# A change to a kernel

A Trainium2 kernel in raw Bass. Each change is traced through the code before it is run; then its result is given, and at the end why.

## The inputs

From the reference program:

~~~python
D_MODEL = 1024
BATCH = 1
SEQ = 256
DEPTH = 1
GRID_W = 64
CTX_LEN = 256
D_MIX = D_MODEL
GLA_WIDTH = D_MIX // 2
GLA_HEADS = 4
GLA_DV = GLA_WIDTH // GLA_HEADS
GLA_DK = GLA_DV // 2
GLA_QK = GLA_HEADS * GLA_DK
GATE_RANK = 16
GATE_NORMALIZER = 16.0
CHUNK = 64
CONV_WIDTH = D_MIX - GLA_WIDTH
CONV_K = 3
N_EXPERTS = 32
TOP_K = 4
D_FF = D_MODEL
SWIGLU_LIMIT = 7.0
SWIGLU_ALPHA = 1.702
MOE_BLOCK = 256
EPS = 1e-6
Q_END = GLA_QK
K_END = Q_END + GLA_QK
V_END = K_END + GLA_WIDTH
R_END = V_END + GLA_WIDTH
AF_END = R_END + GATE_RANK
AB_END = AF_END + GATE_RANK
B_END = AB_END + CONV_WIDTH
C_END = B_END + CONV_WIDTH
PROJ_WIDTH = C_END + CONV_WIDTH
PROJ_SPLITS = (Q_END, K_END, V_END, R_END, AF_END, AB_END, B_END, C_END)
kernel_name = 'hybrid_gla_shortconv_moe_dit'
_drawn_inputs = setup_inputs
def setup_inputs(seed: int = 0) -> dict:
    key = jax.random.key(seed)
    ks = jax.random.split(key, 23)
    def nrm(k, shape, scale):
        return jax.random.normal(k, shape, jnp.float32) * scale
    return {
        'x': nrm(ks[0], (BATCH, SEQ, D_MODEL), 1.0),
        'c': nrm(ks[1], (BATCH, D_MODEL), 1.0),
        'ctx': nrm(ks[2], (BATCH, CTX_LEN, D_MODEL), 1.0),
        'c_ctx': nrm(ks[3], (D_MODEL,), 1.0),
        'w_ada': nrm(ks[4], (DEPTH, D_MODEL, 6 * D_MODEL), D_MODEL ** -0.5),
        'b_ada': nrm(ks[5], (DEPTH, 6 * D_MODEL), 0.01),
        'norm1_w': 1.0 + nrm(ks[6], (DEPTH, D_MODEL), 0.02),
        'w_in': nrm(ks[7], (DEPTH, D_MODEL, PROJ_WIDTH), D_MODEL ** -0.5),
        'a_up_f': nrm(ks[8], (DEPTH, GATE_RANK, GLA_QK), GATE_RANK ** -0.5),
        'a_bias_f': nrm(ks[9], (DEPTH, GLA_QK), 0.5),
        'a_up_b': nrm(ks[10], (DEPTH, GATE_RANK, GLA_QK), GATE_RANK ** -0.5),
        'a_bias_b': nrm(ks[11], (DEPTH, GLA_QK), 0.5),
        'gla_norm_w': 1.0 + nrm(ks[12], (DEPTH, GLA_DV), 0.02),
        'conv_w': nrm(ks[13], (DEPTH, CONV_K, CONV_WIDTH), CONV_K ** -0.5),
        'w_out': nrm(ks[14], (DEPTH, D_MIX, D_MODEL), D_MIX ** -0.5),
        'norm2_w': 1.0 + nrm(ks[15], (DEPTH, D_MODEL), 0.02),
        'router_w': nrm(ks[16], (DEPTH, D_MODEL, N_EXPERTS), D_MODEL ** -0.5),
        'router_b': nrm(ks[17], (DEPTH, N_EXPERTS), 0.01),
        'w_gu': nrm(ks[18], (DEPTH, N_EXPERTS, D_MODEL, 2 * D_FF), D_MODEL ** -0.5),
        'b_gu': nrm(ks[19], (DEPTH, N_EXPERTS, 2 * D_FF), 0.01),
        'w_dn': nrm(ks[20], (DEPTH, N_EXPERTS, D_FF, D_MODEL), D_FF ** -0.5),
        'b_dn': nrm(ks[21], (DEPTH, N_EXPERTS, D_MODEL), 0.01),
        'final_norm_w': 1.0 + nrm(ks[22], (D_MODEL,), 0.02),
    }
def setup_inputs(seed=0):
    import zlib
    import numpy as np
    out = dict(_drawn_inputs(seed))
    spreads = {}
    factors = {'gla_norm_w': 10.329,
     'router_b': 11.22,
     'b_gu': 8.0,
     'b_dn': 29.017,
     'final_norm_w': 24.199,
     'norm2_w': 2.675}
    for name, (base, spread) in spreads.items():
        noise = np.random.default_rng([zlib.crc32(name.encode()), seed]).standard_normal(out[name].shape)
        drawn = base * np.exp(spread * noise) if base else spread * noise
        out[name] = jnp.asarray(drawn.astype(out[name].dtype))
    for name, factor in factors.items():
        out[name] = (out[name] * factor).astype(out[name].dtype)
    return out
~~~

## The kernel

This version passes the check below. Parts that the changes do not touch are left out, as marked.

~~~python
from contextlib import ExitStack
import concourse.bass as bass
from concourse import mybir
F32 = mybir.dt.float32
F32R = mybir.dt.float32r
BF16 = mybir.dt.bfloat16
I32 = mybir.dt.int32
U32 = mybir.dt.uint32
ALU = mybir.AluOpType
ACT = mybir.ActivationFunctionType
AX = mybir.AxisListType
P = 128
D = 1024
KC = D // P
NT = 512
SEQ = 256
GRID_W = 64
HEADS, DK, DV = 4, 64, 128
QK = HEADS * DK
GLA_W = HEADS * DV
CONV_W = D - GLA_W
RANK = 16
CH = 64
NCH = SEQ // CH
E = 32
TOPK = 4
FF = D
LIMIT, ALPHA, EPS = 7.0, 1.702, 1e-6
GATE_NORM = 16.0
Q0, V0, R0 = 0, 2 * QK, 2 * QK + GLA_W
AF0 = R0 + GLA_W
B0 = AF0 + 2 * RANK
C0, X0 = B0 + CONV_W, B0 + 2 * CONV_W
TOK = 64
ITEMS = E + (SEQ * TOPK - E) // TOK
GROUP = 4
GROUPS = -(-ITEMS // GROUP)
ICOLS = GROUPS * GROUP + 1
SLOTS = 6
GU, DN = 4, 2
SPLIT = 6
PIECE = SPLIT // 2
HI_BUFS = 3
WHOLE = KC - SPLIT
ADA = [("ada", NT * n) for n in range(12)]
HEAD_TILES = (ADA[0:5] + [("in", Q0)] + ADA[5:7] + [("in", V0)] + ADA[7:9] + [("in", R0), ("in", C0), ADA[9]]
              + [("in", X0), ("in", B0), ADA[10], ("out", 0), ("out", NT), ADA[11]])
NHEAD = len(HEAD_TILES)
FIRST_SLOT = (-NHEAD) % SLOTS
def head_slot(t):
    return (t + FIRST_SLOT) % SLOTS
def head_nth(t):
    return sum(head_slot(u) == head_slot(t) for u in range(t))
LAST_JOB = [f"ada{col // NT}" if what == "ada" else
            {("in", Q0): "qk3", ("in", V0): "v3", ("in", R0): "r1", ("in", C0): "c1", ("in", X0): "x1",
             ("in", B0): "b1", ("out", 0): "wo01", ("out", NT): "wo11"}[what, col] for what, col in HEAD_TILES]
HEAD_USES = [sum(head_slot(t) == j for t in range(NHEAD)) for j in range(SLOTS)]
JOBS = {}
BANK_USES = [0] * 8
def add_job(name, bank):
    JOBS[name] = (bank, BANK_USES[bank])
    BANK_USES[bank] += 1
# ... lines 63 to 66 left out
    def job(name, banks):
        n = turn.get(banks, 0)
        turn[banks] = n + 1
        add_job(name, banks[n % len(banks)])
# ... lines 71 to 74 left out
        for half in range(2):
# ... lines 76 to 97 left out
        for half in range(2):
# ... lines 99 to 114 left out
    for half in range(2):
# ... lines 116 to 119 left out
        for half in range(2):
# ... lines 121 to 128 left out
def hybrid_layer(nc, x, c, ctx_tok, c_ctx, w_ada, b_ada, norm1_w, w_in, a_up_f, a_bias_f, a_up_b, a_bias_b,
# ... lines 130 to 132 left out
    with ExitStack() as stack:
        base = (nc.sbuf_base + 63) // 64 * 64
        cursor = [base]
        def at(name, shape, dt=F32, offset=None):
            n = 4
            for s in shape[1:]:
                n *= s
            if dt == BF16:
                n //= 2
            n = (n + 31) // 32 * 32
            o = cursor[0] if offset is None else offset
            if offset is None:
                cursor[0] += n
            return nc.alloc_sbuf_tensor_at(name, shape, dt, offset=o)
# ... lines 147 to 162 left out
        eps_col = at("eps_col", [P, 1])
# ... lines 164 to 198 left out
        ada_bias = at("ada_bias", [P, 2, NT])
# ... lines 200 to 205 left out
        up_blk = at("up_blk", [2 * RANK, 2 * QK])
        a_bias = at("a_bias", [P, 2 * QK])
# ... lines 208 to 217 left out
        glan_bc = at("glan_bc", [P, DV], offset=g2_at + 2048)
        w_aa = at("w_aa", [P, KC, 2 * RANK], offset=g2_at + 2560)
# ... lines 220 to 222 left out
        sums = at("sums", [P, 16])
        rstd = at("rstd", [P, 16])
# ... lines 225 to 229 left out
        r_rows = at("r_rows", [P, 2, GLA_W], offset=h1_at)
        qk_rows = at("qk_rows", [P, 2, 2 * QK], offset=h1_at + 4096)
# ... lines 232 to 237 left out
        o_sq = at("o_sq", [P, 2, GLA_W], offset=hnT_at + 12288)
# ... lines 239 to 276 left out
        bank = [stack.enter_context(nc.psum_tensor(f"bank{b}", [P, NT], F32)) for b in range(8)]
# ... lines 278 to 281 left out
        def sem(name):
            return stack.enter_context(nc.semaphore(name))
        def sems(name, n):
            return [sem(f"{name}{i}") for i in range(n)]
# ... lines 286 to 289 left out
        l_c, l_x, l_norm, l_aa, l_up, l_abias, l_glan, l_conv = (
            sem(f"load_{n}") for n in ("c", "x", "norm", "aa", "up", "abias", "glan", "conv"))
        l_bias4, l_bias = sem("load_ada_bias4"), sems("load_ada_bias", 2)
        l_xres, l_norm2, l_router, l_bgu, l_bdn, l_fin, stored = (
            sem(n) for n in ("load_xres", "load_norm2", "load_router", "load_bgu", "load_bdn", "load_fin", "stored"))
# ... lines 295 to 302 left out
        z_step, e_step, ln_step, la_ready = (sem(n) for n in ("z_step", "exp_step", "ln_step", "la_ready"))
        k_ready, bx, qd_ready = sem("k_end_ready"), sem("b_exp"), sem("qk_decayed")
        conv_step, yconv, st_step, sc_zero = (
            sem(n) for n in ("conv_step", "y_conv", "state_step", "scores_zeroed"))
        o_step, o_sum, o_root, r_sig, r_silu, y_ready = (
            sem(n) for n in ("o_step", "o_sum", "o_root", "r_sigmoid", "r_silu", "y_rows"))
        h1_ready, h_sq, h_root, h_step, hn2_ready = (
            sem(n) for n in ("h1_ready", "h_sq", "h_root", "h_step", "hn2_ready"))
        rt, rt_exp, rt_sel, rt_pos, rt_own, rt_T, tab_ready, it_ready = (
            sem(n) for n in ("route_step", "route_exp", "selected", "positions", "owners", "routeT_ready",
# ... lines 313 to 325 left out
        def await_bank(eng, name):
            b, n = JOBS[name]
            if n:
                eng.wait_ge(read[b], n)
            return bank[b]
        def await_job(eng, name):
            b, n = JOBS[name]
            eng.wait_ge(full[b], n + 1)
            return bank[b]
        def after_job(eng, name):
            b, n = JOBS[name]
            eng.wait_ge(full[b], n + 1)
        def filled(ins, name):
            ins.then_inc(full[JOBS[name][0]], 1)
        def was_read(ins, name):
            ins.then_inc(read[JOBS[name][0]], 1)
        def after_read(eng, name):
            b, n = JOBS[name]
            eng.wait_ge(read[b], n + 1)
        def tok(g):
            return lambda k: hnT[:, g // 2, k, (g % 2) * P:(g % 2 + 1) * P]
        block = stack.enter_context(nc.Block())
        @block.sync
        def _(sp):
            source = {"ada": w_ada[0], "in": w_in[0], "out": w_out[0]}
            sp.dma_start(c_rows[0:KC, :], c[0].rearrange("(k p) -> k p", p=P)).then_inc(l_c, 16)
            sp.dma_start(c_rows[KC:2 * KC, :], c_ctx.rearrange("(k p) -> k p", p=P)).then_inc(l_c, 16)
            for t, (what, col) in enumerate(HEAD_TILES):
                j, n = head_slot(t), head_nth(t)
                if n:
                    after_job(sp, LAST_JOB[t - SLOTS])
                sp.dma_start(ring[:, j], source[what].rearrange("(k p) n -> p k n", p=P)[:, :, col:col + NT])\
                    .then_inc(landed[j], 16)
                if t in (1, 2):
                    half, src = t - 1, (x, ctx_tok)[t - 1]
                    sp.dma_start(x_mix[half * 64:half * 64 + 64], src[0].rearrange("(m p) n -> p m n", p=64))\
                        .then_inc(l_x, 16)
            for j in range(SLOTS):
                after_job(sp, LAST_JOB[NHEAD - SLOTS + j])
                w, col = (w_gu, NT * j) if j < GU else (w_dn, NT * (j - GU))
                sp.dma_start(ring[:, j], w[0, 0].rearrange("(k p) n -> p k n", p=P)[:, :, col:col + NT])\
                    .then_inc(landed[j], 16)
            sp.wait_ge(tab_ready, 1)
            n_items = sp.value_load(table[0:1, ICOLS:ICOLS + 1], min_val=1, max_val=ITEMS)
# ... lines 370 to 381 left out
            for j in range(SLOTS):
                sp.wait_ge(used[j], n_items + 1)
            sp.dma_start(fin_n[:, :], final_norm_w.partition_broadcast(P)).then_inc(l_fin, 16)
            for t in range(2):
                sp.wait_ge(f_step, 10 + 2 * t)
# ... lines 387 to 389 left out
        def _(pool):
            def made(ins, name=None):
                step[0] += 1
                ins.then_inc(pool_step, 1)
                pool.wait_ge(pool_step, step[0])
                if name:
                    at_step[name] = step[0]
            def select(view, op, base_, pattern, mult, fill):
                return pool.affine_select(out=view, in_=view, compare_op=op, fill=fill, base=base_,
                                          pattern=pattern, channel_multiplier=mult)
            made(pool.memset(ident[:, :], 0.0))
            made(pool.memset(ones[:, :], 1.0))
            made(pool.memset(eps_col[:, :], EPS))
            made(pool.memset(one_col[:, :], 1.0))
            made(select(ident[:, :], ALU.not_equal, 0, [[-1, P]], 1, 1.0), "ident")
            pool.dma_start(ada_bias4[:, :, :].rearrange("p t n -> p (t n)"), b_ada[0, 0:4 * NT].partition_broadcast(P))\
                .then_inc(l_bias4, 16)
            pool.dma_start(norm_bc[:, :], norm1_w[0].partition_broadcast(P)).then_inc(l_norm, 16)
            for t in (4, 5):
                pool.dma_start(ada_bias[:, t % 2, :], b_ada[0, t * NT:(t + 1) * NT].partition_broadcast(P))\
                    .then_inc(l_bias[t % 2], 16)
            pool.dma_start(w_aa[:, :, :], w_in[0].rearrange("(k p) n -> p k n", p=P)[:, :, AF0:AF0 + 2 * RANK])\
                .then_inc(l_aa, 16)
            made(pool.memset(up_blk[:, :], 0.0))
            pool.dma_start(up_blk[0:RANK, 0:QK], a_up_f[0]).then_inc(l_up, 16)
            pool.dma_start(up_blk[RANK:2 * RANK, QK:2 * QK], a_up_b[0]).then_inc(l_up, 16)
            pool.dma_start(a_bias[:, 0:QK], a_bias_f[0].partition_broadcast(P)).then_inc(l_abias, 16)
            pool.dma_start(a_bias[:, QK:2 * QK], a_bias_b[0].partition_broadcast(P)).then_inc(l_abias, 16)
            pool.dma_start(glan_bc[:, :], gla_norm_w[0].partition_broadcast(P)).then_inc(l_glan, 16)
            for m in (up_to, beyond):
                made(pool.memset(m[:, :, :], 1.0 / GATE_NORM))
            made(pool.memset(in_chunk[:, :], 0.0))
            made(select(up_to[:, 0, :], ALU.is_ge, 0, [[1, P]], -1, 0.0))
            made(select(up_to[:, 1, :], ALU.is_ge, 0, [[-1, P]], 1, 0.0))
            made(select(beyond[:, 0, :], ALU.is_gt, 0, [[-1, P]], 1, 0.0))
            made(select(beyond[:, 1, :], ALU.is_gt, 0, [[1, P]], -1, 0.0))
            for m in (up_to, beyond):
                made(pool.memset(m[0:CH, :, CH:P], 0.0))
                made(pool.memset(m[CH:P, :, 0:CH], 0.0))
            made(pool.memset(in_chunk[0:CH, 0:1], 1.0 / GATE_NORM))
            made(pool.memset(in_chunk[CH:P, 1:2], 1.0 / GATE_NORM))
            made(pool.iota(slot_no[:, :, :], pattern=[[0, 2], [1, TOK]], base=1, channel_multiplier=0,
                      allow_small_or_imprecise_dtypes=True))
            made(pool.memset(fold[:, :], 0.0))
            for half in range(2):
                rows = fold[half * TOK:(half + 1) * TOK, :]
                made(select(rows, ALU.not_equal, 0, [[-1, TOK]], 1, 1.0), "scan")
            with nc.allow_non_contiguous_dma(reason="conv taps, by channel"):
                for tap in range(3):
                    pool.dma_start(conv_k[:, tap, :], conv_w[0, tap].rearrange("(f p) -> p f", p=P))\
                        .then_inc(l_conv, 16)
            pool.wait_ge(mod_ready, 1)
            pool.dma_start(norm_bc[:, :], norm2_w[0].partition_broadcast(P)).then_inc(l_norm2, 16)
            pool.wait_ge(z_step, 4)
            made(pool.memset(keep[:, :, :, :], 1.0))
            for half in range(2):
                rows = keep[half * CH:(half + 1) * CH]
                made(select(rows[:, :, 0, :], ALU.is_ge, 0, [[0, HEADS], [1, CH]], -1, 0.0))
                made(select(rows[:, :, 1, :], ALU.is_ge, 0, [[0, HEADS], [-1, CH]], 1, 0.0), "keep")
            for t in range(6, 12):
                pool.wait_ge(ada_used, t - 1)
                pool.dma_start(ada_bias[:, t % 2, :], b_ada[0, t * NT:(t + 1) * NT].partition_broadcast(P))\
                    .then_inc(l_bias[t % 2], 16)
                if t == 10:
                    pool.wait_ge(y_ready, 2)
                    pool.dma_start(h1[:, :, :], x[0].rearrange("(t p) n -> p t n", p=P)).then_inc(l_xres, 16)
                    after_job(pool, "yT1")
                    pool.dma_start(bgu_rows[:, :], b_gu[0]).then_inc(l_bgu, 16)
            pool.dma_start(r_w[:, :, :], router_w[0].rearrange("(k p) e -> p k e", p=P)).then_inc(l_router, 16)
            pool.dma_start(r_b[:, :], router_b[0].partition_broadcast(P)).then_inc(l_router, 16)
            exact = dict(allow_small_or_imprecise_dtypes=True)
            made(pool.iota(e_no[:, :], pattern=[[1, E]], base=0, channel_multiplier=0, **exact))
# ... lines 462 to 468 left out
            made(select(tri[:, :], ALU.is_ge, 0, [[1, P]], -1, 0.0), "tables")
            after_job(pool, "h2T11")
            pool.wait_ge(part_r, 2)
            pool.dma_start(bdn_rows[:, :], b_dn[0]).then_inc(l_bdn, 16)
        @block.scalar
        def _(act):
            def copy(o, i):
                return act.activation(o, i, ACT.Copy)
            act.wait_ge(l_c, 32)
            act.activation(c_sig[:, :], c_rows[:, :], ACT.Sigmoid).then_inc(c_sigd, 1)
            act.wait_ge(l_x, 32)
            for m in range(4):
                act.activation(hnT[:, 0, 4 * (m % 2):4 * (m % 2) + 4, :], x_mix[:, m, :].rearrange("p (a b) -> p a b", a=4),
                               ACT.Square, accum_out=sums[:, m:m + 1]).then_inc(sq_done, 1)
                act.wait_ge(sq_done, m + 1)
            act.wait_ge(pool_step, at_step["ident"])
            act.activation(rstd[:, 0:4], sums[:, 0:4], ACT.Sqrt, bias=eps_col[:, 0:1], scale=1.0 / D)\
                .then_inc(rs_sqrt, 1)
            for m in range(4):
                for half in range(2):
                    ps = await_job(act, f"hnT{m}{half}")
                    src = ps[:, :].rearrange("p (k s t) -> p s k t", k=4, s=2)
                    for s in range(2):
                        ins = copy(hnT[:, s, 4 * half:4 * half + 4, m * 64:(m + 1) * 64], src[:, s])
                        if s:
                            was_read(ins, f"hnT{m}{half}")
            ps = await_job(act, "aa")
            was_read(copy(aT[:, :], ps[0:2 * RANK, :]), "aa")
            for g in range(4):
                ps = await_job(act, f"qk{g}")
                if g < 2:
                    was_read(copy(qk_rows[:, g, :], ps[:, :]), f"qk{g}")
                else:
                    was_read(copy(k_ctx[:, g - 2, :], ps[:, 0:QK]), f"qk{g}")
            for g in range(4):
                act.wait_ge(z_step, 4 + g + 1)
                act.activation(la[:, g, :], la[:, g, :], ACT.Exp).then_inc(e_step, 1)
            for g in range(4):
                act.wait_ge(e_step, g + 1)
                act.activation(la[:, g, :], la[:, g, :], ACT.Ln, bias=one_col[:, 0:1]).then_inc(ln_step, 1)
            for g in range(4):
                ps = await_job(act, f"v{g}")
# ... lines 511 to 517 left out
            for t in range(2):
                ps = await_job(act, f"bT{t}")
                src = ps[:, :].rearrange("p (d t) -> p d t", d=4)
                if t == 0:
                    act.wait_ge(full[JOBS["bT1"][0]], JOBS["bT1"][1] + 1)
                act.activation(q_dec[:, :, t * P:(t + 1) * P], src, ACT.Exp).then_inc(bx, 1)
                was_read(act.activation(k_inv[:, :, t * P:(t + 1) * P], src, ACT.Exp, scale=-1.0), f"bT{t}")
            for t in range(2):
                ps = await_job(act, f"r{t}")
                was_read(copy(r_rows[:, t, :], ps[:, :]), f"r{t}")
            for half in range(2):
                ps = await_job(act, f"c{half}")
                was_read(copy(conv_u[:, 2 * half:2 * half + 2, :], ps[:, :].rearrange("p (f t) -> p f t", f=2)),
                         f"c{half}")
            for t in range(2):
                ps = await_job(act, f"oi{t}")
                if t == 0:
                    act.wait_ge(yconv, 2)
                was_read(copy(o_rows[:, t, :], ps[:, :]), f"oi{t}")
            act.wait_ge(o_sum, 2)
            act.activation(rstd[:, 4:12], sums[:, 4:12], ACT.Sqrt, bias=eps_col[:, 0:1], scale=1.0 / DV)\
                .then_inc(o_root, 1)
            for t in range(2):
                act.activation(o_sq[:, t, :], r_rows[:, t, :], ACT.Sigmoid).then_inc(r_sig, 1)
            for t in range(2):
                ps = await_job(act, f"yT{t}")
                was_read(copy(yT[:, 0:4, t * P:(t + 1) * P], ps[:, :].rearrange("p (f t) -> p f t", f=4)), f"yT{t}")
            for t in range(2):
                act.wait_ge(h1_ready, 4)
                act.activation(hn2[:, t, :], h1[:, t, :], ACT.Square, accum_out=sums[:, 12 + t:13 + t])\
                    .then_inc(h_sq, 1)
            act.wait_ge(h_sq, 2)
            act.activation(rstd[:, 12:14], sums[:, 12:14], ACT.Sqrt, bias=eps_col[:, 0:1], scale=1.0 / D)\
                .then_inc(h_root, 1)
            for t in range(2):
                act.wait_ge(hn2_ready, t + 1)
                copy(hn2_parts[:, t, 0, :], hn2[:, t, :]).then_inc(part_a, 1)
                for half in range(2):
                    ps = await_job(act, f"h2T{t}{half}")
                    was_read(copy(h2T[:, 4 * half:4 * half + 4, t * P:(t + 1) * P],
                                  ps[:, :].rearrange("p (k t) -> p k t", k=4)), f"h2T{t}{half}")
            act.wait_ge(rt, 3)
            act.activation(soft[:, :, :], soft[:, :, :], ACT.Exp).then_inc(rt_exp, 1)
# ... lines 561 to 563 left out
            def xs_first():
                copy(xs[:, :, 0:TOK], gather_ps[:, :].rearrange("p (k m) -> p k m", k=KC)).then_inc(xs_hi_s, 1)
            def y_first(h):
                act.activation(y_hi[:, h * NT:(h + 1) * NT], mm[h][:, :], ACT.Copy, scale=slot_w[:, 0:1])\
                    .then_inc(yhi_s[h], 1)
            act.activation(sums[:, 0:1], eps_col[:, 0:1], ACT.Sigmoid)
            ps = await_job(act, "bias0")
            was_read(copy(bias_items[:, 0:8, :], ps[:, 0:8 * ICOLS].rearrange("p (f i) -> p f i", f=8)), "bias0")
# ... lines 572 to 575 left out
            with act.Fori(0, GROUPS) as g:
                with act.If(g * GROUP < n_items):
                    with act.Fori(0, GROUP) as r:
                        i = act.snap(g * GROUP + r)
                        with act.If(i < n_items):
                            i4 = act.snap(i * GU)
                            def halve(j):
                                act.wait_ge(landed[j], 16 * (i + HEAD_USES[j] + 1))
                                b = (j - HI_BUFS) % SLOTS
                                act.wait_ge(used[b], i + (2 if j >= HI_BUFS else 1))
                                for p in range(2):
                                    k = WHOLE + p * PIECE
                                    copy(w_hi[:, j % HI_BUFS, p], ring[:, j, k:k + PIECE, :]).then_inc(hi_done, 1)
                            def rows(j):
                                act.wait_ge(used[j], i + 2)
                                copy(gu_rows[:, j * NT:(j + 1) * NT], mm[j % 2][:, :]).then_inc(rows_out, 1)
                            def sigmoid(j):
                                act.wait_ge(gate_c, i4 + j + 1)
                                act.activation(sig[:, j % 2], gu_c[:, j % 2, 0:2, :], ACT.Sigmoid, scale=ALPHA)\
                                    .then_inc(sig_done, 1)
                            halve(0)
# ... lines 597 to 623 left out
            y_first(1)
            act.activation(rstd_f[:, 0:2], eps_col[:, 0:1].broadcast_to([P, 2]), ACT.Sqrt).then_inc(f_sq, 1)
            act.wait_ge(f_sq, 1)
            for t in range(2):
# ... lines 628 to 634 left out
        def _(dve):
# ... lines 636 to 641 left out
            def landed_bias(t):
                if t < 4:
                    dve.wait_ge(l_bias4, 16)
                    return ada_bias4[:, t, :]
                dve.wait_ge(l_bias[t % 2], 16 * (t // 2 - 1))
                return ada_bias[:, t % 2, :]
            def ada_add(t, dst):
                ps = await_job(dve, f"ada{t}")
                was_read(dve.tensor_tensor(dst, ps[:, :], landed_bias(t), ALU.add), f"ada{t}")
                after_read(dve, f"ada{t}")
                dve.engine_nop().then_inc(ada_used, 1)
            def ada_scale(t, dst, cols):
                ps = await_job(dve, f"ada{t}")
                was_read(dve.scalar_tensor_tensor(out=dst, in0=ps[:, :], scalar=1.0, in1=landed_bias(t),
                                                  op0=ALU.add, op1=ALU.add), f"ada{t}")
                after_read(dve, f"ada{t}")
                ins = dve.tensor_tensor(dst, dst, norm_bc[:, cols], ALU.mult)
                ins.then_inc(ada_used, 1)
            def ada_partial(a):
                t = HEAD_TILES.index(ADA[a])
                dve.wait_ge(landed[head_slot(t)], 16 * (head_nth(t) + 1))
                tile = ring[:, head_slot(t)]
                dve.tensor_scalar(tile[:, 0, :], tile[:, 0, :], c_all[:, 0, 0:1], None, ALU.mult)\
                    .then_inc(ada_part, 1)
                for k in range(1, KC):
                    dve.wait_ge(ada_part, KC * (a - 5) + k)
                    dve.scalar_tensor_tensor(out=tile[:, 0, :], in0=tile[:, k, :], scalar=c_all[:, k, 0:1],
                                             in1=tile[:, 0, :], op0=ALU.mult, op1=ALU.add).then_inc(ada_part, 1)
# ... lines 670 to 674 left out
            dve.wait_ge(rs_sqrt, 1)
            dve.reciprocal(rstd[:, 0:4], rstd[:, 0:4]).then_inc(rs_done, 1)
            dve.wait_ge(rs_done, 1)
            dve.wait_ge(ada_used, 4)
# ... lines 679 to 687 left out
            def zrow(g):
                return k_end[:, g].rearrange("p d n -> p (d n)")
            dve.wait_ge(l_abias, 32)
            for g in range(4):
                ps = await_job(dve, f"z{g}")
                was_read(dve.tensor_tensor(zrow(g), ps[:, :], a_bias[:, :], ALU.add), f"z{g}")
                after_read(dve, f"z{g}")
                dve.engine_nop().then_inc(z_step, 1)
# ... lines 696 to 706 left out
            for g in range(4):
                after_read(dve, f"kp{g}")
                after_read(dve, f"qk{g}")
                k_row = qk_rows[:, g, QK:2 * QK] if g < 2 else k_ctx[:, g - 2, :]
                dve.tensor_tensor(k_end[:, g], k_end[:, g], k_row.unsqueeze(1).broadcast_to([P, 2, QK]), ALU.mult)\
                    .then_inc(k_ready, 1)
            ada_add(7, mod[:, 1, NT:2 * NT])
            ada_partial(9)
# ... lines 715 to 743 left out
            for tap, (lo, hi) in ((0, (1, 0)), (2, (0, 1))):
                n_conv += 4
                for f in range(4):
                    dve.wait_ge(conv_step, n_conv - 3 + f)
                    dst = conv_y[:, f, :].rearrange("p (r w) -> p r w", w=GRID_W)[:, :, lo:GRID_W - hi]
                    src = conv_u[:, f, :].rearrange("p (r w) -> p r w", w=GRID_W)[:, :, hi:GRID_W - lo]
                    dve.scalar_tensor_tensor(out=dst, in0=src, scalar=conv_k[:, tap, f:f + 1], in1=dst,
                                             op0=ALU.mult, op1=ALU.add).then_inc(conv_step, 1)
            dve.wait_ge(conv_step, 12)
            for half in range(2):
                ps = await_job(dve, f"b{half}")
                was_read(dve.tensor_tensor(yT[:, 4 + 2 * half:6 + 2 * half, :],
                                           ps[:, :].rearrange("p (f t) -> p f t", f=2),
                                           conv_y[:, 2 * half:2 * half + 2, :], ALU.mult), f"b{half}")
                after_read(dve, f"b{half}")
                dve.engine_nop().then_inc(yconv, 1)
            after_read(dve, "dec")
            for s in range(7):
                for dp in range(4):
                    fwd = dp < 2
                    name = f"kvf{s}" if fwd else f"kvb{s}"
                    ps = await_job(dve, name)
                    kv = ps[:, dp % 2 * DV:(dp % 2 + 1) * DV]
                    if s < 4:
                        ch = s if fwd else 3 - s
                        dst = src = states[:, dp, 0 if fwd else 3, :]
                        dec = decay[:, dp, 4 + ch:5 + ch]
                    else:
                        ch = s - 4 if fwd else 7 - s
                        src = states[:, dp, ch, :]
                        dst = states[:, dp, ch + 1 if fwd else ch - 1, :]
                        dec = decay[:, dp, ch:ch + 1]
                    if s == 0:
                        ins = dve.tensor_copy(dst, kv)
                    else:
                        dve.wait_ge(st_step, 2 * s)
                        after_read(dve, f"kvf{s - 1}")
                        after_read(dve, f"kvb{s - 1}")
                        ins = dve.scalar_tensor_tensor(out=dst, in0=src, scalar=dec, in1=kv,
                                                       op0=ALU.mult, op1=ALU.add)
                    if dp % 2 == 0:
# ... lines 785 to 791 left out
            for t in range(2):
                for odd, name in enumerate((f"sce{t}", f"sco{t}")):
                    ps = await_job(dve, name)
                    was_read(dve.copy_predicated(
                        scores[:, t, odd:HEADS:2].rearrange("p h d t -> p h (d t)"),
                        keep[:, odd:HEADS:2].rearrange("p h d t -> p h (d t)").bitcast(I32),
                        ps[:, 0:2 * P].rearrange("p (h n) -> p h n", h=2)), name)
            dve.wait_ge(l_glan, 16)
            for t in range(2):
                after_read(dve, f"oi{t}")
# ... lines 802 to 806 left out
                after_read(dve, f"oe{t}")
                after_read(dve, f"oo{t}")
                dve.tensor_tensor(o_sq[:, t, :], o_rows[:, t, :], o_rows[:, t, :], ALU.mult).then_inc(o_step, 1)
            for t in range(2):
                dve.wait_ge(o_step, t + 1)
                dve.tensor_reduce(sums[:, 4 + 4 * t:8 + 4 * t], o_sq[:, t, :].rearrange("p (h v) -> p h v", h=HEADS),
                                  AX.X, ALU.add).then_inc(o_sum, 1)
            dve.wait_ge(o_root, 1)
            dve.reciprocal(rstd[:, 4:12], rstd[:, 4:12]).then_inc(o_step, 1)
            for t in range(2):
                dve.wait_ge(r_sig, t + 1)
                dve.tensor_tensor(r_rows[:, t, :], r_rows[:, t, :], o_sq[:, t, :], ALU.mult).then_inc(r_silu, 1)
            dve.wait_ge(o_step, 3)
            for t in range(2):
                view = o_rows[:, t, :].rearrange("p (h v) -> p h v", h=HEADS)
                dve.tensor_tensor(view, view, rstd[:, 4 + 4 * t:8 + 4 * t].unsqueeze(2).broadcast_to([P, HEADS, DV]),
                                  ALU.mult).then_inc(o_step, 1)
                dve.wait_ge(o_step, 4 + 2 * t)
                dve.tensor_tensor(view, view, glan_bc[:, :].unsqueeze(1).broadcast_to([P, HEADS, DV]), ALU.mult)\
                    .then_inc(o_step, 1)
                dve.wait_ge(o_step, 5 + 2 * t)
                dve.wait_ge(r_silu, t + 1)
                dve.tensor_tensor(o_rows[:, t, :], o_rows[:, t, :], r_rows[:, t, :], ALU.mult).then_inc(y_ready, 1)
            ada_scale(9, mod[:, 0, NT:2 * NT], slice(NT, 2 * NT))
            dve.wait_ge(l_xres, 16)
            for half in range(2):
                cols = slice(half * NT, (half + 1) * NT)
                for t in range(2):
                    n = 2 * half + t
                    ps = await_job(dve, f"wo{half}{t}")
                    if n:
                        dve.wait_ge(h1_ready, n)
                    was_read(dve.tensor_tensor(scaled[:, :], ps[:, :], g1_bc[:, cols], ALU.mult), f"wo{half}{t}")
                    after_read(dve, f"wo{half}{t}")
                    dve.tensor_tensor(h1[:, t, cols], h1[:, t, cols], scaled[:, :], ALU.add)\
                        .then_inc(h1_ready, 1)
            dve.wait_ge(h_root, 1)
            dve.reciprocal(rstd[:, 12:14], rstd[:, 12:14]).then_inc(h_step, 1)
            dve.wait_ge(h_step, 1)
            for t in range(2):
                dve.scalar_tensor_tensor(out=hn2[:, t, :], in0=h1[:, t, :], scalar=rstd[:, 12 + t:13 + t],
                                         in1=mod[:, 0, :], op0=ALU.mult, op1=ALU.mult).then_inc(h_step, 1)
                dve.wait_ge(h_step, 2 + t)
                dve.tensor_tensor(hn2[:, t, :], hn2[:, t, :], mod[:, 1, :], ALU.add).then_inc(hn2_ready, 1)
            for t in range(2):
                dve.wait_ge(part_a, t + 1)
                dve.tensor_tensor(resid[:, t, :], hn2[:, t, :], hn2_parts[:, t, 0, :], ALU.subtract)\
                    .then_inc(part_r, 1)
            dve.tensor_copy(ident_bf[:, :], ident[:, :]).then_inc(part_r, 1)
            ada_add(10, g2_bc[:, 0:NT])
            ada_add(11, g2_bc[:, NT:2 * NT])
            dve.wait_ge(l_router, 32)
# ... lines 859 to 882 left out
            dve.wait_ge(rt, 8)
            dve.reciprocal(soft_r[:, :], soft_s[:, :]).then_inc(rt, 1)
            dve.wait_ge(rt, 9)
            dve.tensor_tensor(w_top[:, :, :], soft[:, :, :], soft_r[:, :].unsqueeze(2).broadcast_to([P, 2, TOPK]),
# ... lines 887 to 931 left out
            def make_picks(i):
                for t in range(2):
                    col = item_pos[:, t, bass.ds(i, 1)]
                    dve.tensor_scalar(pick[:, t, :], slot_no[:, :, :].rearrange("p a b -> p (a b)"), col, None,
                                      ALU.is_equal).then_inc(pick_ready, 1)
                    dve.tensor_scalar(pick_w[:, t, :], slot_no[:, :, :].rearrange("p a b -> p (a b)"), col,
                                      item_w[:, t, bass.ds(i, 1)], ALU.is_equal, ALU.mult).then_inc(pickw_ready, 1)
# ... lines 939 to 943 left out
            def xs_second():
                dve.tensor_tensor(xs[:, :, TOK:2 * TOK], gather_ps[:, :].rearrange("p (k m) -> p k m", k=KC),
                                  xs[:, :, 0:TOK].bitcast(F32), ALU.subtract).then_inc(xs_ready, 1)
            def y_second(h):
                cols = slice(h * NT, (h + 1) * NT)
                dve.scalar_tensor_tensor(out=y_lo[:, cols], in0=mm[h][:, :], scalar=slot_w[:, 0:1],
                                         in1=y_hi[:, cols].bitcast(F32), op0=ALU.mult, op1=ALU.subtract)\
                    .then_inc(ylo_s[h], 1)
# ... lines 952 to 965 left out
                            def rest(j, pieces=range(2)):
                                for p in pieces:
                                    k = WHOLE + p * PIECE
                                    dve.wait_ge(hi_done, i12 + 2 * j + p + 1)
                                    dve.tensor_tensor(ring_lo[j][:, k:k + PIECE, :], ring[:, j, k:k + PIECE, :],
                                                      w_hi[:, j % HI_BUFS, p].bitcast(F32), ALU.subtract).then_inc(lo_done, 1)
                            def clamp(j):
                                dve.wait_ge(folded, i4 + j + 1)
                                b = gu_b[:, j % 2]
                                dve.tensor_tensor(b, fold_ps[:, (j % 2) * 256:(j % 2) * 256 + 256]
                                                  .rearrange("p (f t) -> p f t", f=4),
                                                  bias_items[:, 4 * j:4 * j + 4, bass.ds(i, 1)].broadcast_to([P, 4, TOK]),
                                                  ALU.add).then_inc(biased, 1)
                                dve.wait_ge(biased, i4 + j + 1)
                                dve.tensor_scalar(gu_c[:, j % 2, 0:2, :], b[:, 0:2, :], LIMIT, None, ALU.min)\
                                    .then_inc(gate_c, 1)
                                dve.tensor_scalar(gu_c[:, j % 2, 2:4, :], b[:, 2:4, :], LIMIT, -LIMIT, ALU.min, ALU.max)\
                                    .then_inc(up_c, 1)
# ... lines 984 to 1038 left out
            for t in range(2):
                dve.wait_ge(f_root, t + 1)
                dve.reciprocal(rstd_f[:, t:t + 1], rstd_f[:, t:t + 1]).then_inc(f_step, 1)
                dve.wait_ge(f_step, 9 + 2 * t)
                dve.scalar_tensor_tensor(out=fin_y[:, t, :], in0=fin_y[:, t, :], scalar=rstd_f[:, t:t + 1],
                                         in1=fin_n[:, :], op0=ALU.mult, op1=ALU.mult).then_inc(f_step, 1)
        @block.tensor
        def _(pe):
            def tile_landed(t):
                pe.wait_ge(landed[head_slot(t)], 16 * (head_nth(t) + 1))
            def product(ps, lhs, t, cols=slice(0, NT)):
                for k in range(KC):
                    ins = pe.matmul(ps, lhs(k), ring[:, head_slot(t), k, cols], start=(k == 0), stop=(k == KC - 1))
                return ins
# ... lines 1053 to 1058 left out
            def ada(a, lhs):
                t = HEAD_TILES.index(ADA[a])
                tile_landed(t)
                ps = await_bank(pe, f"ada{a}")
                filled(product(ps[:, :], lhs, t), f"ada{a}")
            def ada_sum(a):
                pe.wait_ge(ada_part, KC * (a - 4))
                ps = await_bank(pe, f"ada{a}")
                filled(pe.matmul(ps[:, :], ones[:, :], ring[:, head_slot(HEAD_TILES.index(ADA[a])), 0, :],
                                 start=True, stop=True), f"ada{a}")
# ... lines 1069 to 1080 left out
            after_read(pe, "hnT31")
            pe.wait_ge(l_aa, 16)
            ps = await_bank(pe, "aa")
            for s in range(2):
# ... lines 1085 to 1098 left out
            after_read(pe, "aa")
            pe.wait_ge(l_up, 32)
            for g in range(4):
                ps = await_bank(pe, f"z{g}")
# ... lines 1103 to 1139 left out
            for n, what in enumerate("cxb"):
# ... lines 1141 to 1150 left out
                if what == "c":
                    ada_sum(9)
            pe.wait_ge(k_ready, 4)
            after_read(pe, "v3")
            after_read(pe, "v2")
# ... lines 1156 to 1273 left out
            def gather():
                for k in range(KC):
                    for t in range(2):
                        for part in range(3):
                            ins = pe.matmul(gather_ps[:, k * TOK:(k + 1) * TOK], hn2_parts[:, t, part, k * P:(k + 1) * P],
                                            pick[:, t, 0:TOK], start=(t == 0 and part == 0),
                                            stop=(t == 1 and part == 2))
                ins.then_inc(gathered, 1)
            def scatter(last):
                for t in range(2):
                    for h in range(2):
                        for n, src in enumerate((y_hi, y_lo)):
                            ins = pe.matmul(acc[2 * t + h][:, :], put[:, t * P:(t + 1) * P],
                                            src[:, h * NT:(h + 1) * NT], start=False, stop=(last and n == 1),
                                            skip_group_check=True)
                    if last:
                        ins.then_inc(scattered, 1)
            def biases(half):
                ps = await_bank(pe, f"bias{half}")
                for n in range(8):
                    j, part = (8 * half + n) // 4, (8 * half + n) % 4
                    first = 2 * P * (2 * j + part % 2) + part // 2
                    ins = pe.matmul(ps[:, n * ICOLS:(n + 1) * ICOLS], bgu_rows[:, first:first + 2 * P - 1:2], own[:, :],
                                    start=True, stop=True)
                filled(ins, f"bias{half}")
# ... lines 1299 to 1324 left out
                            def whole(j, lhs, chunks):
                                for k in chunks:
                                    pe.matmul(mm[j % 2][:, :], lhs[:, k, :].bitcast(F32), ring[:, j, k, :],
                                              start=(k == 0), stop=False)
                            def split(j, lhs):
                                for p in range(2):
                                    pe.wait_ge(lo_done, i12 + 2 * j + p + 1)
                                    if j == 4:
                                        pe.wait_ge(act_ready, i4 + 3 + p)
                                    for s in range(PIECE):
                                        k = WHOLE + p * PIECE + s
                                        for n, half in enumerate((w_hi[:, j % HI_BUFS, p, s, :], ring_lo[j][:, k, :])):
                                            ins = pe.matmul(mm[j % 2][:, :], lhs[:, k, :], half,
                                                            start=False, stop=(k == KC - 1 and n == 1))
                                ins.then_inc(used[j], 1)
                            def gate_up(j):
                                pe.wait_ge(landed[j], 16 * (i + HEAD_USES[j] + 1))
                                if j < 2:
                                    pe.wait_ge(ylo_s[j], i + 1)
                                else:
                                    pe.wait_ge(rows_out, i4 + j - 1)
                                whole(j, xs, range(WHOLE))
                                split(j, xs)
                            def fold_rows(j):
                                pe.wait_ge(rows_out, i4 + j + 1)
                                if j:
                                    pe.wait_ge(biased, i4 + j)
                                for part in range(4):
                                    first = 2 * P * (2 * j + part % 2) + part // 2
                                    col = (j % 2) * 256 + part * TOK
                                    ins = pe.matmul(fold_ps[:, col:col + TOK], gu_rows[:, first:first + 2 * P - 1:2],
                                                    fold[:, :], start=True, stop=True)
                                ins.then_inc(folded, 1)
# ... lines 1358 to 1400 left out
_INS = ['x', 'c', 'ctx', 'c_ctx', 'w_ada', 'b_ada', 'norm1_w', 'w_in', 'a_up_f', 'a_bias_f', 'a_up_b', 'a_bias_b',
        'gla_norm_w', 'conv_w', 'w_out', 'norm2_w', 'router_w', 'router_b', 'w_gu', 'b_gu', 'w_dn', 'b_dn',
        'final_norm_w']
_OUTS = [((1, 256, 1024), 'float32')]
def kernel(**inputs):
# ... lines 1406 to 1411 left out
    for name in _INS:
        a = _np.ascontiguousarray(inputs[name])
        arrays[f"in_{name}_dram"] = a
        args.append(nc.dram_tensor(f"in_{name}_dram", a.shape, _mybir.dt.from_np(a.dtype), kind="ExternalInput").ap())
    for i, (shape, dtype) in enumerate(_OUTS):
        dt = _mybir.dt.from_np(_np.dtype(dtype))
        args.append(nc.dram_tensor(f"out_{i}_dram", shape, dt, kind="ExternalOutput").ap())
# ... lines 1419 to 1423 left out
~~~

## The check

Each version is built for the chip and then run in the instruction-level simulator with its race detector on. The run must end, and the outputs must be finite and agree with the reference within bounds. A version can fail by a data race, a semaphore race, a deadlock, NaN or inf, wrong values, a read of memory that it has not written, or a refusal by the build. The simulator fills memory that was never written with NaN and refuses most reads of bytes that still belong to an earlier tile.

## Change 1, to the kernel above

~~~diff
--- before.py
+++ after.py
@@ -356,8 +356,8 @@
                     after_job(sp, LAST_JOB[t - SLOTS])
                 sp.dma_start(ring[:, j], source[what].rearrange("(k p) n -> p k n", p=P)[:, :, col:col + NT])\
                     .then_inc(landed[j], 16)
-                if t in (1, 2):
-                    half, src = t - 1, (x, ctx_tok)[t - 1]
+                if t in (2, 3):
+                    half, src = t - 2, (x, ctx_tok)[t - 2]
                     sp.dma_start(x_mix[half * 64:half * 64 + 64], src[0].rearrange("(m p) n -> p m n", p=64))\
                         .then_inc(l_x, 16)
             for j in range(SLOTS):
@@ -405,17 +405,6 @@
             pool.dma_start(ada_bias4[:, :, :].rearrange("p t n -> p (t n)"), b_ada[0, 0:4 * NT].partition_broadcast(P))\
                 .then_inc(l_bias4, 16)
             pool.dma_start(norm_bc[:, :], norm1_w[0].partition_broadcast(P)).then_inc(l_norm, 16)
-            for t in (4, 5):
-                pool.dma_start(ada_bias[:, t % 2, :], b_ada[0, t * NT:(t + 1) * NT].partition_broadcast(P))\
-                    .then_inc(l_bias[t % 2], 16)
-            pool.dma_start(w_aa[:, :, :], w_in[0].rearrange("(k p) n -> p k n", p=P)[:, :, AF0:AF0 + 2 * RANK])\
-                .then_inc(l_aa, 16)
-            made(pool.memset(up_blk[:, :], 0.0))
-            pool.dma_start(up_blk[0:RANK, 0:QK], a_up_f[0]).then_inc(l_up, 16)
-            pool.dma_start(up_blk[RANK:2 * RANK, QK:2 * QK], a_up_b[0]).then_inc(l_up, 16)
-            pool.dma_start(a_bias[:, 0:QK], a_bias_f[0].partition_broadcast(P)).then_inc(l_abias, 16)
-            pool.dma_start(a_bias[:, QK:2 * QK], a_bias_b[0].partition_broadcast(P)).then_inc(l_abias, 16)
-            pool.dma_start(glan_bc[:, :], gla_norm_w[0].partition_broadcast(P)).then_inc(l_glan, 16)
             for m in (up_to, beyond):
                 made(pool.memset(m[:, :, :], 1.0 / GATE_NORM))
             made(pool.memset(in_chunk[:, :], 0.0))
@@ -434,6 +423,18 @@
             for half in range(2):
                 rows = fold[half * TOK:(half + 1) * TOK, :]
                 made(select(rows, ALU.not_equal, 0, [[-1, TOK]], 1, 1.0), "scan")
+            pool.wait_ge(l_x, 32)
+            for t in (4, 5):
+                pool.dma_start(ada_bias[:, t % 2, :], b_ada[0, t * NT:(t + 1) * NT].partition_broadcast(P))\
+                    .then_inc(l_bias[t % 2], 16)
+            pool.dma_start(w_aa[:, :, :], w_in[0].rearrange("(k p) n -> p k n", p=P)[:, :, AF0:AF0 + 2 * RANK])\
+                .then_inc(l_aa, 16)
+            made(pool.memset(up_blk[:, :], 0.0))
+            pool.dma_start(up_blk[0:RANK, 0:QK], a_up_f[0]).then_inc(l_up, 16)
+            pool.dma_start(up_blk[RANK:2 * RANK, QK:2 * QK], a_up_b[0]).then_inc(l_up, 16)
+            pool.dma_start(a_bias[:, 0:QK], a_bias_f[0].partition_broadcast(P)).then_inc(l_abias, 16)
+            pool.dma_start(a_bias[:, QK:2 * QK], a_bias_b[0].partition_broadcast(P)).then_inc(l_abias, 16)
+            pool.dma_start(glan_bc[:, :], gla_norm_w[0].partition_broadcast(P)).then_inc(l_glan, 16)
             with nc.allow_non_contiguous_dma(reason="conv taps, by channel"):
                 for tap in range(3):
                     pool.dma_start(conv_k[:, tap, :], conv_w[0, tap].rearrange("(f p) -> p f", p=P))\
@@ -529,6 +530,11 @@
                 ps = await_job(act, f"c{half}")
                 was_read(copy(conv_u[:, 2 * half:2 * half + 2, :], ps[:, :].rearrange("p (f t) -> p f t", f=2)),
                          f"c{half}")
+            after_job(act, "qkT1")
+            act.wait_ge(k_ready, 4)
+            for t in range(2):
+                after_read(act, f"r{t}")
+                act.activation(qk_rows[:, t, :], r_rows[:, t, :], ACT.Sigmoid).then_inc(r_sig, 1)
             for t in range(2):
                 ps = await_job(act, f"oi{t}")
                 if t == 0:
@@ -538,17 +544,17 @@
             act.activation(rstd[:, 4:12], sums[:, 4:12], ACT.Sqrt, bias=eps_col[:, 0:1], scale=1.0 / DV)\
                 .then_inc(o_root, 1)
             for t in range(2):
-                act.activation(o_sq[:, t, :], r_rows[:, t, :], ACT.Sigmoid).then_inc(r_sig, 1)
-            for t in range(2):
                 ps = await_job(act, f"yT{t}")
                 was_read(copy(yT[:, 0:4, t * P:(t + 1) * P], ps[:, :].rearrange("p (f t) -> p f t", f=4)), f"yT{t}")
-            for t in range(2):
-                act.wait_ge(h1_ready, 4)
+            act.activation(rstd[:, 12:13], eps_col[:, 0:1], ACT.Sqrt).then_inc(h_sq, 1)
+            act.wait_ge(h_sq, 1)
+            for t in range(2):
+                act.wait_ge(h1_ready, 3 + t)
                 act.activation(hn2[:, t, :], h1[:, t, :], ACT.Square, accum_out=sums[:, 12 + t:13 + t])\
                     .then_inc(h_sq, 1)
-            act.wait_ge(h_sq, 2)
-            act.activation(rstd[:, 12:14], sums[:, 12:14], ACT.Sqrt, bias=eps_col[:, 0:1], scale=1.0 / D)\
-                .then_inc(h_root, 1)
+                act.wait_ge(h_sq, 2 + t)
+                act.activation(rstd[:, 12 + t:13 + t], sums[:, 12 + t:13 + t], ACT.Sqrt, bias=eps_col[:, 0:1],
+                               scale=1.0 / D).then_inc(h_root, 1)
             for t in range(2):
                 act.wait_ge(hn2_ready, t + 1)
                 copy(hn2_parts[:, t, 0, :], hn2[:, t, :]).then_inc(part_a, 1)
@@ -757,6 +763,9 @@
                                            conv_y[:, 2 * half:2 * half + 2, :], ALU.mult), f"b{half}")
                 after_read(dve, f"b{half}")
                 dve.engine_nop().then_inc(yconv, 1)
+            for t in range(2):
+                dve.wait_ge(r_sig, t + 1)
+                dve.tensor_tensor(r_rows[:, t, :], r_rows[:, t, :], qk_rows[:, t, :], ALU.mult).then_inc(r_silu, 1)
             after_read(dve, "dec")
             for s in range(7):
                 for dp in range(4):
@@ -813,9 +822,6 @@
                                   AX.X, ALU.add).then_inc(o_sum, 1)
             dve.wait_ge(o_root, 1)
             dve.reciprocal(rstd[:, 4:12], rstd[:, 4:12]).then_inc(o_step, 1)
-            for t in range(2):
-                dve.wait_ge(r_sig, t + 1)
-                dve.tensor_tensor(r_rows[:, t, :], r_rows[:, t, :], o_sq[:, t, :], ALU.mult).then_inc(r_silu, 1)
             dve.wait_ge(o_step, 3)
             for t in range(2):
                 view = o_rows[:, t, :].rearrange("p (h v) -> p h v", h=HEADS)
@@ -840,13 +846,13 @@
                     after_read(dve, f"wo{half}{t}")
                     dve.tensor_tensor(h1[:, t, cols], h1[:, t, cols], scaled[:, :], ALU.add)\
                         .then_inc(h1_ready, 1)
-            dve.wait_ge(h_root, 1)
-            dve.reciprocal(rstd[:, 12:14], rstd[:, 12:14]).then_inc(h_step, 1)
-            dve.wait_ge(h_step, 1)
-            for t in range(2):
+            for t in range(2):
+                dve.wait_ge(h_root, t + 1)
+                dve.reciprocal(rstd[:, 12 + t:13 + t], rstd[:, 12 + t:13 + t]).then_inc(h_step, 1)
+                dve.wait_ge(h_step, 2 * t + 1)
                 dve.scalar_tensor_tensor(out=hn2[:, t, :], in0=h1[:, t, :], scalar=rstd[:, 12 + t:13 + t],
                                          in1=mod[:, 0, :], op0=ALU.mult, op1=ALU.mult).then_inc(h_step, 1)
-                dve.wait_ge(h_step, 2 + t)
+                dve.wait_ge(h_step, 2 * t + 2)
                 dve.tensor_tensor(hn2[:, t, :], hn2[:, t, :], mod[:, 1, :], ALU.add).then_inc(hn2_ready, 1)
             for t in range(2):
                 dve.wait_ge(part_a, t + 1)
~~~

### Trace

1. The hunks, in order.
 - SP: the two `x_mix` loads follow head tiles 2 and 3 instead of 1 and 2 (`l_x`).
 - Pool: the loads of `ada_bias`, `w_aa`, `up_blk`, `a_bias` and `glan_bc`, with the `up_blk` memset, move behind the mask building and a new `pool.wait_ge(l_x, 32)`.
 - Scalar: the sigmoid of `r_rows` moves ahead of the `oi` copies and writes `qk_rows` instead of `o_sq` (`r_sig`), with waits on `qkT1`, `k_ready` and the `r{t}` reads.
 - Scalar: the late sigmoids go. A Sqrt into `rstd[:, 12:13]` is added, and Square and Sqrt run per token tile (`h_sq`, `h_root`).
 - Vector: the `r_silu` product moves to just after `yconv` and reads `qk_rows`; its old copy goes.
 - Vector: the reciprocal of `rstd` is per tile, with new `h_step` counts.

2. Does SP still load both halves, and without a new wait? At t=2, `half` is 0 and the source `x`; at t=3, `half` is 1 and the source `ctx_tok`. `NHEAD` is 5+1+2+1+2+3+6 = 20, so `FIRST_SLOT` is 4. Tiles 0 to 5 take slots 4, 5, 0, 1, 2, 3, each with `head_nth` 0. The `if n:` wait is not met before t=6. Both loads are issued unconditionally, and `l_x` reaches 32.

3. Can Pool's new wait close a cycle? It needs only the SP loads of step 2, which depend on no other engine. Vector's `landed_bias(4)` and PE's `l_aa` and `l_up` waits only become later. No cycle.

4. Do the moved Pool steps break `at_step`? `made` counts at trace time, and the printed consumer `at_step["ident"]` is recorded before the move, so its value is unchanged. "scan" now falls before the `up_blk` memset. Does a reader of `up_blk` lose the memset? The memset's `made` waits on `pool_step` before the two `up_blk` DMAs are issued, and PE does `pe.wait_ge(l_up, 32)`, the full count of both DMAs. The order memset, DMA, PE stands without "scan". The masks are still built before "scan".

5. Counts on the moved loads: `l_bias[0]` and `l_bias[1]` each get 16 from t=4 and 5, and the loop over 6 to 11 follows as before. For t=4 the wait is 16*(2-1)=16, for t=11 it is 16*(5-1)=64. `a_bias` gives 32, `l_glan` 16. `w_aa` takes bytes 2560 to 3584 of the `g2_at` region and `glan_bc` 2048 to 2560; they are disjoint. The printed `g2_bc` writes by `ada_add(10)` come after `glan_bc` is read. Aliases in the left-out allocation lines cannot be judged.

6. Is `qk_rows` free when the sigmoid writes it? It has shape [P, 2, 512] at `h1_at + 4096`, exactly 4096 bytes per partition, and `r_rows` fills the 4096 bytes before it. Each write is 512 columns into 512.
 - Vector reads `qk_rows[:, g, QK:2 * QK]` for g=0 and 1 before `k_ready` 2; `act.wait_ge(k_ready, 4)` covers both.
 - The transposes on PE are left out. `after_job(act, "qkT1")` waits for that job's fill, and the Trainium skill's TensorE page states that matmuls complete in program order, so an earlier `qkT0` is covered too.
 - Scalar's own copies into `qk_rows` come before those readers, so the write after them is ordered as well.

7. Is the input `r_rows` complete? `after_read(act, f"r{t}")` waits for the increment attached to the copy that fills row t. A same-engine read therefore does not rest on issue order.

8. Can the new Scalar wait hang? Scalar has by then done the `bT`, `r` and `c` copies. `k_ready` is raised by Vector before `ada_add(7)`, well before the moved product. In the printed text PE's fill of `qkT1` rests on nothing that Scalar does later. Vector then waits on `r_sig` after `yconv`; if `qkT1` were issued behind the state products that Vector drains afterwards, a cycle would result. Its place on PE is left out. The printed neighbours (`qd_ready` beside the early Scalar `bx` exponentials) do not show such an order, so nothing establishes a hang.

9. The moved product: `dve.wait_ge(r_sig, t + 1)`, then `r_rows[:, t]` times `qk_rows[:, t]`, both in SBUF. Scalar's read of `r_rows` ended with `r_sig`, so the in-place write is ordered. The later use still does `dve.wait_ge(r_silu, t + 1)`. With the old sigmoid gone, `o_sq` is only Vector's square, and `o_sum` protects its reduce.

10. Can the `h1` load overwrite live `r_rows` or `qk_rows`? Pool waits `y_ready` 2. The y product for t waits `r_silu` t+1, so both reads of `qk_rows` are finished before the last `y_ready`. PE's reads were finished in step 6. The load is ordered.

11. Does `h1_ready` 3 mean row 0 is whole? The add for `n = 2 * half + t` raises it. Increments 1 to 4 are (half 0, t 0), (0, 1), (1, 0), (1, 1). Vector waits `h1_ready` n before each next product. At 3, both halves of row 0 are written; at 4, both of row 1. The loop's `3 + t` matches. Row 0 may be read while Vector writes `h1[:, 1, NT:]`: other bytes.

12. Square now writes `hn2[:, 0]` possibly while `wo11` still runs. Do those bytes serve that work? Printed operands of that time are `scaled`, `g1_bc`, `h1` row 1 and PE's operands; `hn2`'s address is left out, so no overlap is shown and none is excluded.

13. The `h_sq` values: the dummy Sqrt gives 1 and is waited for; Square 0 gives 2 (wait 2), Square 1 gives 3 (wait 3). The dummy's write to `rstd` column 12 is complete before the real Sqrt there. Its input `eps_col` was made before "ident", which Scalar already waited for. `h_root` reaches 1, then 2.

14. Vector's `h_step`: t=0 reciprocal 1 (wait 1), product 2 (wait 2); t=1 reciprocal 3 (wait 3), product 4 (wait 4). These equal `2 * t + 1` and `2 * t + 2`. Each reciprocal touches only column 12+t, after `h_root` t+1. Square on row 1 and Vector's product on row 0 of `hn2` are disjoint, and Vector enters row 1 only after `h_root` 2, which follows Square 1. `hn2_ready` still rises in row order, and Scalar waits for it only after both roots, so no cycle forms. No other printed line waits on `h_sq` or `h_step`.

15. Operand legality: Sigmoid and Sqrt on SBUF fp32 with a per-partition `eps_col` bias, and single-column reciprocals, are forms the engines already use here. No space is added.

16. Weighing: no printed line shows a fault, and all rewritten counts agree. The riskiest new access is the sigmoid's write into `qk_rows`, closed by `after_job(act, "qkT1")` and `act.wait_ge(k_ready, 4)`. The remaining doubt is an unprinted alias of `hn2` or of the `qk_rows` bytes, which would show as a data race. The forecast is a pass.

Verdict before the run: it passes the check (chance of passing: 81 in 100).

### Result

The version passed the check.

## Why change 1 passed

A near version failed with a data race:

~~~text
RaceCondition: Single-core race (core 0)
WRITE(qk_rows_119) without proper synchronization with prior op READ(qk_rows_119) which is DVE instruction #76, but this WRITE is only synchronized with DVE instructions through #75.
Prior Instruction I-872 : DVE TensorTensor wait:S[bank_read4]>=1 out=[dt.float32@k_end_116_set:[[2048, 128], [1, 512]]] in=[dt.float32@k_end_116_set:[[2048, 128], [1, 512]], dt.float32@qk_rows_119_set+256:[[1024, 128], [0, 2], [1, 256]]] op=AluOpType.mult  update:S[k_end_ready]++1
[cut]
~~~

From that version to this one:

~~~diff
--- before.py
+++ after.py
@@ -532,4 +532,5 @@
                          f"c{half}")
             after_job(act, "qkT1")
+            act.wait_ge(k_ready, 4)
             for t in range(2):
                 after_read(act, f"r{t}")
~~~

The riskiest edit is Scalar's early sigmoid, `act.activation(qk_rows[:, t, :], r_rows[:, t, :], ACT.Sigmoid)`, which overwrites `qk_rows`. Its `QK:2 * QK` columns are still an operand of Vector's `k_end` product for g = 0 and 1, whose loop increments `k_ready` once per g. `act.wait_ge(k_ready, 4)` holds the sigmoid until all four products are done. `after_job(act, "qkT1")` covers the transposes; their PE lines are not printed.

The near version lacked only that `k_ready` wait. Its message names a write to `qk_rows` against the read by DVE instruction #76: a multiply into `k_end`, reading `qk_rows` from element 256 (`QK`) with a zero step over two directions, updating `k_end_ready`. That is the printed product. Scalar was ordered with Vector only through #75. The deciding rule comes from the message and the code: a write on one engine needs a wait that covers the last read on another.

The first version's sigmoid wrote `o_sq`, so the overwrite did not exist there. Three other risks close in the printed code: `h1_ready` 3 means both halves of row 0 are added, `h_step` counts 1 to 4 match their waits, and `r_silu` still precedes `y_ready`, so the `h1` load waits behind the last `qk_rows` reads.

On a chip. No chip run of this version is shown, and a pass in the simulator leaves that open.

The trace in hindsight. The forecast was right. Step 6 decided it: it named Vector's reads of `qk_rows[:, g, QK:2 * QK]` and the wait on `k_ready` 4, which is exactly what the near version lacked. No step that bears on the verdict is false; step 9's remark that `o_sum` protects the reduce is inexact, since `dve.wait_ge(o_step, t + 1)` orders the reduce behind the square and `o_sum` only holds Scalar's Sqrt behind the reduce.

Step 6's PE half, step 8 (place of `qkT1`) and step 12 (address of `hn2`) rested on left-out lines. The pass settles for the simulator that the new `qkT1` wait does not hang and that the earlier Square into `hn2` meets no race.

To carry over. When a change reuses a buffer as scratch earlier than before, list each engine that still reads the old contents and check that the new writer waits on a semaphore covering the last read of each; a wait on one reader engine does not cover another, unless that engine had itself waited for the other's last read before the increment.
